# A change to a kernel

A Trainium2 kernel in Tile. Each change is traced through the code before it is run; then its result is given, and at the end why.

## The inputs

From the reference program:

~~~python
D_MODEL = 1024
BATCH = 1
SEQ = 1024
DEPTH = 1
GRID_W = 64
CTX_LEN = 256
SSD_HEADS = 16
SSD_HEAD_DIM = 64
SSD_INNER = SSD_HEADS * SSD_HEAD_DIM
SSD_GROUPS = 2
SSD_STATE = 128
SSD_CONV = 5
SSD_CHUNK = 128
SSD_XBC = SSD_INNER + 2 * SSD_GROUPS * SSD_STATE
SSD_COLS = SSD_XBC + 2 * SSD_HEADS
FFT_GROUPS = 4
FFT_GROUP_DIM = 128
FFT_WIDTH = FFT_GROUPS * FFT_GROUP_DIM
GMLP_GROUPS = 4
GMLP_GROUP_DIM = 128
GMLP_WIDTH = GMLP_GROUPS * GMLP_GROUP_DIM
GMLP_CHUNK = 128
N_BRANCH = 3
D_FF = 2816
FFN_CONV = 3
EPS = 1e-6
OFF_DT = SSD_XBC
OFF_Z = SSD_COLS
OFF_FFT = OFF_Z + SSD_INNER
OFF_GMLP = OFF_FFT + FFT_WIDTH
OFF_GATE = OFF_GMLP + 2 * GMLP_WIDTH
IN_COLS = OFF_GATE + N_BRANCH * D_MODEL
IN_SPLIT = (OFF_DT, OFF_Z, OFF_FFT, OFF_GMLP, OFF_GATE)
kernel_name = "hybrid_ssd_fnet_gmlp_convffn_dit"
_first_inputs = setup_inputs
_narrow_inputs = setup_inputs
~~~

The reference program's inputs, by name, type and shape:

~~~text
x: float32 [1, 1024, 1024]
c: float32 [1, 1024]
ctx: float32 [1, 256, 1024]
c_ctx: float32 [1024]
w_mod: float32 [1, 1024, 6144]
b_mod: float32 [1, 6144]
norm1_w: float32 [1, 1024]
w_in: float32 [1, 1024, 7200]
ssd_conv_w: float32 [1, 5, 1536]
ssd_conv_b: float32 [1, 1536]
ssd_a_log: float32 [1, 2, 16]
ssd_dt_bias: float32 [1, 2, 16]
ssd_d: float32 [1, 16]
ssd_norm_w: float32 [1, 1024]
gmlp_w_s: float32 [1, 4, 128, 128]
gmlp_b_s: float32 [1, 4, 128]
w_ssd_o: float32 [1, 1024, 1024]
w_fft_o: float32 [1, 512, 1024]
w_gmlp_o: float32 [1, 512, 1024]
w_out: float32 [1, 1024, 1024]
norm2_w: float32 [1, 1024]
ffn_w_up: float32 [1, 1024, 5632]
ffn_conv_w: float32 [1, 3, 5632]
ffn_conv_b: float32 [1, 5632]
ffn_w_down: float32 [1, 2816, 1024]
final_norm_w: float32 [1024]
~~~

## The kernel

This version passes the check below. Parts that the changes do not touch are left out, as marked.

~~~python
import math
from contextlib import ExitStack, nullcontext
import concourse.bass as bass
import concourse.tile as tile
from concourse import mybir
from concourse._compat import with_exitstack
F32 = mybir.dt.float32
F32R = mybir.dt.float32r
AF = mybir.ActivationFunctionType
ALU = mybir.AluOpType
AX = mybir.AxisListType
P = 128
# ... lines 13 to 17 left out
NCH = L // P
# ... lines 19 to 27 left out
def hybrid_block_kernel(ctx: ExitStack, tc: tile.TileContext, a, dbg=None):
    nc = tc.nc
    V, S, G, PE, SY = nc.vector, nc.scalar, nc.gpsimd, nc.tensor, nc.sync
    def pool(name, bufs=1, **kw):
# ... lines 32 to 39 left out
    dram = pool("dram", space=bass.MemoryType.DRAM)
    def ps_big(name):
        return psm.tile([P, 1024], F32, tag="mm", name=name)
    def ps_small(name, tag="c"):
        return pss.tile([P, 512], F32, tag=tag, name=name)
# ... lines 45 to 48 left out
    def bc(ap, shape):
        return ap.broadcast_to(shape)
# ... lines 51 to 57 left out
    ident, ones = cst[:, 0, :], cst[:, 1, :]
# ... lines 59 to 98 left out
    S.activation(sc_, cvec, AF.Tanh, scale=0.5)
# ... lines 100 to 102 left out
    S.activation(csp[:, :, 0:2], sc_, AF.Copy)
# ... lines 104 to 110 left out
    def wsplit(src, shape, name, lo_eng=None, raw=None):
# ... lines 112 to 114 left out
        r = wpool.tile([P, n], F32, tag="w", name=name + "r") if raw is None else raw
        h = wpool.tile([P, n], F32R, tag="w", name=name + "h")
        l = wpool.tile([P, n], F32R, tag="w", name=name + "l")
        if src is not None:
            SY.dma_start(r.rearrange("p (k c) -> p k c", k=shape[1]), src)
        S.activation(h, r, AF.Copy)
# ... lines 121 to 126 left out
    def mm3(outs, w, xs, nk, start=True, stop=True, k0=0):
        wh, wl = w
        for k in range(nk):
            xh, xl = xs(k0 + k)
            st, sp = start and k == 0, stop and k == nk - 1
            for o, sl in outs:
                PE.matmul(o, wh[:, k, :], xh[:, sl], start=st, stop=False)
            for o, sl in outs:
                PE.matmul(o, wh[:, k, :], xl[:, sl], start=False, stop=False)
            for o, sl in outs:
                last_op["mm"] = PE.matmul(o, wl[:, k, :], xh[:, sl], start=False, stop=sp)
    def f32(t):
        return t.bitcast(F32)
    def halves(ps):
        return [(ps[:, 0:512], slice(0, 512)), (ps[:, 512:1024], slice(512, 1024))]
    def split(src, hi, lo, lo_eng=None):
        S.activation(hi, src, AF.Copy)
        return (lo_eng or G).tensor_tensor(lo, src, hi.bitcast(F32), op=ALU.subtract)
    last_op = {}
    def rstd_bcast(ss, n, dim, out, diag, tags, name, scale=1.0):
# ... lines 147 to 150 left out
        for i, tg in enumerate(tags):
# ... lines 152 to 154 left out
            V.tensor_tensor(dg.rearrange("p (n c) -> p n c", n=m), bc(ident.unsqueeze(1), [P, m, P]),
                            bc(r_[:, 4 * i:4 * i + m].unsqueeze(2), [P, m, P]), op=ALU.mult)
            ps = ps_small(f"rb{name}{i}", tg)
            last_op["PE"] = PE.matmul(ps[:, 0:w_], ones, dg, start=True, stop=True)
            if out is not None:
                S.activation(out[:, 512 * i:512 * i + w_], ps[:, 0:w_], AF.Copy)
        return ps[:, 0:w_]
    def tok_sums(ps, src, n, c0=0):
        for t in range(n):
            PE.matmul(ps[:, c0 + t:c0 + t + 1], src[:, t * P:(t + 1) * P], ones[:, 0:1], start=True, stop=True)
    psx = ps_small("psx", "c")
# ... lines 166 to 175 left out
    tok_sums(psx, qx[0], NCH)
    ssx = psx[:, 0:NCH]
    rbx = tpool.tile([P, L], F32, tag="tmp", name="rbx", bufs=1)
    dgx = tpool.tile([P, L], F32, tag="zz", name="dgx", bufs=1)
    with tc.high_priority(offset=CHAIN):
        rstd_bcast(ssx, NCH, float(D), rbx, dgx, ("y", "c2"), "x")
    hch = ctxp.tile([P, KT, LC], F32R, name="hch")
    hcl = ctxp.tile([P, KT, LC], F32R, name="hcl")
    pssc = ps_small("pssc", "c")
# ... lines 185 to 191 left out
    for t in range(2):
        for k in range(2):
            PE.matmul(pssc[:, t:t + 1], qc[0][0][:, k, t * P:(t + 1) * P], ones[:, 0:1], start=k == 0, stop=k == 1)
# ... lines 195 to 198 left out
    psmod = ps_small("psmod", "t")
    mods = const.tile([P, KT, 2, 2], F32, name="mods")
    crow = [p_[0:4, 256:512] for p_ in (psmod, ps_small("psrow", "c"))]
    mrt = s2.tile([4, 2, 256], F32, tag="CT", name="mrow")
    mrow = [mrt[:, i, :] for i in range(2)]
    def mod_rows(k):
        for i in range(2):
            wm = wm0[k][i]
            wh = s2.tile([P, 4, 256], F32R, tag="BT", name=f"wmh{k}{i}")
            wl = s2.tile([P, 4, 256], F32R, tag="Bt", name=f"wml{k}{i}")
            S.activation(wh, wm, AF.Copy)
            (G if i == 0 and k > 1 else V).tensor_tensor(wl, wm, f32(wh), op=ALU.subtract)
            for r in range(4):
                for q in range(2):
                    PE.matmul(crow[k % 2], csp[:, 4 * i + r, :], (wh, wl)[q][:, r, :], start=i + r + q == 0,
# ... lines 214 to 216 left out
    Hr = [dram.tile([P, L], F32, name=f"Hr{k}") for k in range(KT)]
# ... lines 218 to 220 left out
    for k in range(KT):
        mod_rows(k)
        with tc.high_priority(offset=CHAIN):
            for s_ in range(2):
                o = 4 * k + 2 * s_
                PE.matmul(psmod[:, o:o + 2], mrow[k % 2][:, s_ * P:(s_ + 1) * P], sel, start=True, stop=True)
            V.tensor_tensor(mods[:, k], psmod[:, 4 * k:4 * k + 4].rearrange("p (s v) -> p s v", s=2),
                            bc(bmod[:, k:k + 9:8].unsqueeze(2), [P, 2, 2]), op=ALU.add)
            V.scalar_tensor_tensor(mods[:, k, 1], mods[:, k, 1], 1.0, bc(n1w[:, k:k + 1], [P, 2]),
# ... lines 230 to 244 left out
        S.activation(xk, xk, AF.Identity, bias=shl)
        with tc.issue_after(last_op["h"].ins):
            SY.dma_start(Hr[k], xk)
    with tc.issue_after(last_op["h"].ins):
        V.tensor_scalar(cw, cw, 0.5, None, op0=ALU.mult)
        V.tensor_scalar(cb_, cb_, 0.5, None, op0=ALU.mult)
        S.activation(aneg, aneg, AF.Exp)
# ... lines 252 to 255 left out
        S.activation(acc, ps, AF.Identity, bias=cb_[:, t:t + 1], scale=cw[:, t, 2:3])
# ... lines 257 to 261 left out
    def silu_half(dst, acc, tmp):
        S.activation(tmp, acc, AF.Tanh)
        V.scalar_tensor_tensor(dst, tmp, 1.0, acc, op0=ALU.add, op1=ALU.mult)
    def dt_chain(src, n, pl, nm, keep):
        w_ = n * 32
        psd = ps_small("psdt" + nm, "t")
        for t in range(n):
            PE.transpose(out=psd[:, t * 64:t * 64 + 64], in_=src[:, t * P:(t + 1) * P], identity=ident[0:64, 0:64])
# ... lines 270 to 273 left out
        V.tensor_tensor(u, p3[:, :, 0, :], bc(dtb.unsqueeze(1), sh), op=ALU.add)
        V.tensor_tensor(u, u, p3[:, :, 1, :], op=ALU.add)
        V.scalar_tensor_tensor(w, u, -1.0, u, op0=ALU.mult, op1=ALU.max)
        S.activation(w, w, AF.Exp, scale=-1.0)
# ... lines 278 to 289 left out
        V.tensor_tensor(la, dt, bc(aneg.unsqueeze(1), sh), op=ALU.mult)
        psc = ps_small("pscum" + nm, "c")
        pst = ps_small("pstot" + nm, "c2")
        pc3 = psc[:, 0:w_].rearrange("p (n h) -> p n h", n=n)
        PE.matmul(psc[:, 0:w_ // 2], mge, la[:, :, 0:16], start=True, stop=True)
        PE.matmul(psc[:, w_ // 2:w_], mle, la[:, :, 16:32], start=True, stop=True)
        PE.matmul(pst[:, 0:w_], ones, la.rearrange("p n h -> p (n h)"), start=True, stop=True)
# ... lines 297 to 302 left out
        pt3 = pst[:, 0:w_].rearrange("p (n h) -> p n h", n=n)
        V.tensor_tensor(wd, pt3, r, op=ALU.subtract)
        S.activation(wd, wd, AF.Exp)
        V.tensor_tensor(wd, wd, dt, op=ALU.mult)
        S.activation(et, pt3, AF.Exp)
        return dt, cum, wd, et, r
    Std = dram.tile([2, 2, P, 512], F32, name="Std")
    wdt = ctxp.tile([P, KT, 64], F32R, name="wdt")
    S.activation(wdt[:, :, 0:32], wdr, AF.Copy)
    G.tensor_tensor(wdt[:, :, 32:64], wdr, f32(wdt)[:, :, 0:32], op=ALU.subtract)
    def dt_mm(outs, xs):
        for k in range(KT):
            for q in range(2):
                for o, sl in outs:
                    PE.matmul(o, wdt[:, k, :], xs(k)[q][:, sl], start=k + q == 0, stop=k + q == KT)
    def ctx_dt():
        ps = ps_small("psdc", "y")
        dt_mm([(ps[0:64, 0:LC], slice(0, LC))], hc)
        s_ = ctxp.tile([64, LC], F32, tag="acc", name="dtc_s", bufs=2)
        S.activation(s_, ps[0:64, 0:LC], AF.Copy)
        _, _, wd, et, _ = dt_chain(s_, 2, ctxp, "c", ctxp)
        return wd, et
    def latent_dt():
        ps = [ps_small(f"psdl{q}", ("c", "c2")[q]) for q in range(2)]
        dt_mm([(ps[q][0:64, :], slice(512 * q, 512 * q + 512)) for q in range(2)], hx)
        s_ = tpool.tile([64, L], F32, tag="tmp", name="dt_s", bufs=1)
        for q in range(2):
            S.activation(s_[:, 512 * q:512 * q + 512], ps[q][0:64, :], AF.Copy)
        return dt_chain(s_, NCH, ddp, "l", sp)
    cm = []
    def ctx_post(t, ps):
        Xc, Bc = cm[0:2]
        acc_ = ctxp.tile([P, LC], F32, tag="acc", name=f"cacc{t}", bufs=2)
        tmp_ = ctxp.tile([P, LC], F32, tag="tmp", name=f"ctmp{t}", bufs=2)
        conv5(ps[:, 0:LC], LC, t, acc_)
        silu_half(acc_, acc_, tmp_)
        pst_ = ps_small(f"pstc{t}", "t")
        for i in range(2):
            PE.transpose(out=pst_[:, i * P:(i + 1) * P], in_=acc_[:, i * P:(i + 1) * P], identity=ident)
        pv = pst_[:, 0:2 * P].rearrange("p (c x) -> p c x", c=2)
        dst = Xc[:, :, t * P:(t + 1) * P] if t < 8 else Bc[:, :, t - 8, :]
        S.activation(dst, pv, AF.Copy)
    def ctx_tile(t, wt=None):
        wt = wt or win(T_XBC + t, f"wc{t}")
        ps = ps_small(f"psc{t}", ("y", "c")[t % 2])
        mm3([(ps[:, 0:LC], slice(0, LC))], wt, hc, KT)
        ctx_post(t, ps)
    def ctx_state(g):
        Xc, Bc, xws, st = cm
        for d_ in range(2):
            order = (0, 1) if d_ == 0 else (1, 0)
            o = d_ * 16 + g * 8
            pss_ = []
            for c in order:
                xw = xws[:, c].rearrange("p (h q) -> p h q", h=8)
                V.tensor_tensor(xw, Xc[:, c, g * 512:(g + 1) * 512].rearrange("p (h q) -> p h q", h=8),
                                bc(wdc[:, c, o:o + 8].unsqueeze(2), [P, 8, 64]), op=ALU.mult)
                p_ = ps_small(f"pS{g}{d_}{c}", "c" if c == order[0] else "c2")
                PE.matmul(p_, Bc[:, c, g, :], xws[:, c], start=True, stop=True)
                pss_.append(p_)
            V.tensor_tensor(st.rearrange("p (h q) -> p h q", h=8), pss_[0].rearrange("p (h q) -> p h q", h=8),
                            bc(etc_[:, order[1], o:o + 8].unsqueeze(2), [P, 8, 64]), op=ALU.mult)
            V.tensor_tensor(st, st, pss_[1], op=ALU.add)
            SY.dma_start(Std[d_, g], st)
    Xd = [dram.tile([NCH, P, 512], F32, name=f"Xd{g}") for g in range(2)]
    Ud = [dram.tile([P, L], F32, name=f"Ud{g}") for g in range(4)]
    Fd = [dram.tile([P, L], F32, name=f"Fd{g}") for g in range(4)]
    yacc, scr = {}, {}
    def xbc_mm(t, ctx_too=False):
        if t in wraw:
            with tc.high_priority(offset=PRE):
                wt = wsplit(None, [P, KT, P], f"wx{t}", raw=wraw[t])
        else:
            with tc.issue_after(last_op["hh"].ins):
                wt = win(T_XBC + t, f"wx{t}")
        ps = ps_big(f"psx{t}")
        mm3(halves(ps), wt, hx, KT)
        if not ctx_too:
            return ps, None
        pc = ps_small(f"psc{t}", "y")
        mm3([(pc[:, 0:LC], slice(0, LC))], wt, hc, KT)
        return ps, pc
    def xbc_post(t, ps, dst):
        ac = tpool.tile([P, L], F32, tag="acc", name=f"acc{t}")
        conv5(ps, L, t, ac)
        tm = tpool.tile([P, L], F32, tag="tmp", name=f"tmp{t}", bufs=1)
# ... lines 389 to 400 stand in the diff
        mm3(halves(ps), wt, hx, KT)
        f_ = tpool.tile([P, L], F32, tag="tmp", name=f"fs{g}", bufs=1)
        S.activation(f_, ps, AF.Copy)
        SY.dma_start(Fd[g], f_)
    def bc_tiles(g):
        return (s2.tile([P, L], F32, tag="BT", name=f"BT{g}"), s2.tile([P, NCH, P], F32, tag="Bt", name=f"Bt{g}"),
                s2.tile([P, L], F32, tag="CT", name=f"CT{g}"))
    def x_tile(g, i, ctx_too=False):
        t = 4 * g + i
        ps, pc = xbc_mm(t, ctx_too)
        ac = xbc_post(t, ps, None)
        if ctx_too:
            ctx_post(t, pc)
# ... lines 414 to 420 stand in the diff
        def filler():
            if fill:
# ... lines 423 to 429 stand in the diff
        yacc[g] = mpool.tile([P, 4, L], F32, tag="m", name=f"yacc{g}")
        for i in range(4):
# ... lines 432 to 444 stand in the diff
        rv = Rd[c, o:o + 8, :].rearrange("(i j) q -> j i q", j=2)
        for j in range(2):
            SY.dma_start(r[64 * j:64 * j + 64], rv[j].partition_broadcast(64))
        S.activation(r, r, AF.Exp)
        return r
    def y_view(g, c):
        return yacc[g][:, :, c * P:(c + 1) * P]
    def y_off(g, c, d_, st, CT, eng):
        ro = decay_rows(c, d_, g)
        po = ps_small(f"po{d_}{g}{c}", ("c", "c2")[d_])
        for i in range(4):
            PE.matmul(po[:, i * P:(i + 1) * P], st[:, i * P:(i + 1) * P], CT[:, c * P:(c + 1) * P],
                      start=True, stop=True)
        t = scr[d_, g][:, 0:512].rearrange("p (i q) -> p i q", i=4)
        V.tensor_tensor(t, po.rearrange("p (i q) -> p i q", i=4), ro, op=ALU.mult)
        yv = y_view(g, c)
        eng.tensor_tensor(yv, yv, t, op=ALU.add)
    def state_step(st, X, c, d_, g, Bt):
        o = d_ * 16 + g * 8
        xw = scr[d_, g][:, 512:1024].rearrange("p (h q) -> p h q", h=8)
        G.tensor_tensor(xw, X.rearrange("p (h q) -> p h q", h=8),
                        bc(wdl[:, c, o:o + 8].unsqueeze(2), [P, 8, 64]), op=ALU.mult)
        p_ = ps_small(f"pS{d_}{g}{c}", ("c", "c2")[d_])
        PE.matmul(p_, Bt[:, c, :], xw.rearrange("p h q -> p (h q)"), start=True, stop=True)
        ns = s2.tile([P, 512], F32, tag=f"st{d_}", name=f"st{d_}{g}{c}")
        G.tensor_tensor(ns.rearrange("p (h q) -> p h q", h=8), st.rearrange("p (h q) -> p h q", h=8),
                        bc(etl[:, c, o:o + 8].unsqueeze(2), [P, 8, 64]), op=ALU.mult)
        last_op["state"] = V.tensor_tensor(ns, ns, p_, op=ALU.add)
        return ns
    def xload(g, c, nm):
        X = s3.tile([P, 512], F32, tag="X" + nm, name=f"X{nm}{g}{c}", bufs=2 if nm == "f" else 1)
        SY.dma_start(X, Xd[g][c])
        return X
    def ssd_group(g, BT, Bt, CT):
        st0 = []
        for d_ in range(2):
            st0.append(s2.tile([P, 512], F32, tag=f"st{d_}", name=f"st{d_}{g}i"))
            SY.dma_start(st0[d_], Std[d_, g])
# ... lines 483 to 500 stand in the diff
            S.activation(cb, pcb[:, 0:P], AF.Copy)
# ... lines 502 to 515 stand in the diff
                V.tensor_tensor(w_, eb.rearrange("p (h q) -> p h q", h=4), bc(cb.unsqueeze(1), [P, 4, P]), op=ALU.mult)
                for h in range(4):
                    hd = (4 * hg + h) * 64
                    j = h % 2
                    i = 2 * hg + h // 2
                    PE.matmul(py[64 * j:64 * j + 64, i * P:(i + 1) * P], X[:, hd:hd + 64], w_[:, h, :],
                              start=True, stop=True)
            yv = y_view(g, c)
            V.tensor_tensor(yv, py.rearrange("p (i q) -> p i q", i=4), yv, op=ALU.add)
            if c < NCH - 1:
                stf = state_step(stf, X, c, 0, g, Bt)
            cb = NCH - 1 - c
            y_off(g, cb, 1, stb, CT, V)
            if cb > 0:
                Xb = xload(g, cb, "b")
                stb = state_step(stb, Xb, cb, 1, g, Bt)
    gi = bc_tiles(0)
    BT, Bt, CT = gi
    psb8, pc8 = xbc_mm(8, True)
    dtl, ncum, wdl, etl, cums = latent_dt()
    xbc_post(8, psb8, BT)
    cmt = mpool.tile([P, 4, L], F32, tag="m", name="ctxm")
    cm += [cmt[:, 0:2, :], cmt[:, 2, 0:512].rearrange("p (c g q) -> p c g q", c=2, g=2),
           cmt[:, 3, :].rearrange("p (c q) -> p c q", c=2), cmt[:, 2, 512:1024]]
    ctx_post(8, pc8)
    tok_major(BT, "b0", Bt, ("t", "c2"))
    with tc.issue_after(last_op["mm"].ins):
        psb10 = xbc_mm(10)[0]
# ... lines 544 to 550 stand in the diff
    S.activation(lds, lds, AF.Ln)
    V.tensor_tensor(lds, lds, cums, op=ALU.subtract)
    for i in range(4):
        PE.transpose(out=psr[:, i * P:(i + 1) * P],
                     in_=(cums, lds)[i // 2][:, 4 * (i % 2):4 * (i % 2) + 4, :].rearrange("p c h -> p (c h)"),
                     identity=ident)
    pr4 = psr.rearrange("p (i q) -> p i q", i=4)
    Rs_ = ddp.tile([P, 2, P], F32, tag="ul", name="Rs_")
    S.activation(Rs_, pr4[:, 0:2], AF.Copy)
    SY.dma_start(Rd.rearrange("(i c) h q -> (c h) i q", i=2), Rs_)
    for j in range(2):
        rh = ddp.tile([P, 2, P], F32R, tag=("rl", "t2l")[j], name=f"rh{j}")
        rl = ddp.tile([P, 2, P], F32R, tag=("ql", "lal")[j], name=f"rl{j}")
# ... lines 564 to 570 stand in the diff
        for t in ts:
            ctx_tile(t)
        if i == 1:
            wdc, etc_ = ctx_dt()
    for g in range(2):
        ctx_state(g)
    ctxp.release()
    ddp.release()
    s3 = pool("s3", bufs=2, side="right")
    neg = s3.tile([P, 2, P], F32, name="neg", bufs=1)
    V.tensor_scalar(neg, msk, -1.0, 1e30, op0=ALU.add, op1=ALU.mult)
    Rt = s3.tile([P, L], F32R, name="Rt", bufs=1)
# ... lines 583 to 588 stand in the diff
        V.tensor_scalar(fcb[:, 0:NFF], fcb[:, 0:NFF], 0.5, None, op0=ALU.mult)
        V.tensor_scalar(ssdn, ssdn, 0.5, None, op0=ALU.mult)
    gi = group_in(1, [lambda g=g: f_tile(g) for g in range(4)])
    ssd_group(1, *gi)
    s3.release()
    Sg = [[dram.tile([P, L], F32, name=f"Sg{b}{d}") for d in range(8)] for b in range(3)]
    Gm = [dram.tile([P, L], F32, name=f"Gm{g}") for g in range(4)]
    Uf = [dram.tile([P, NE + NO], F32, name=f"Uf{i}") for i in range(5)]
    psq = [ps_small("psq0", "t"), None]
    def gelu(ps, dst, nm):
        x2 = tpool.tile([P, L], F32, tag="acc", name="x2" + nm)
        S.activation(x2, ps, AF.Square)
        G.tensor_scalar(x2, x2, 0.044715, 1.0, op0=ALU.mult, op1=ALU.add)
        V.tensor_tensor(x2, x2, ps, op=ALU.mult)
        S.activation(x2, x2, AF.Tanh, scale=0.5 * GELU_C)
        V.scalar_tensor_tensor(dst, x2, 1.0, ps, op0=ALU.add, op1=ALU.mult)
    def u_tile(g):
        wt = win(T_U + g, f"wu{g}")
        ps = ps_big(f"psu{g}")
        mm3(halves(ps), wt, hx, KT)
        u_ = tpool.tile([P, L], F32, tag="tmp", name=f"us{g}", bufs=1)
        gelu(ps, u_, f"u{g}")
        SY.dma_start(Ud[g], u_)
    def z_tile(g, i, qz):
        t = 4 * g + i
        wt = win(T_Z + t, f"wz{t}")
        ps = ps_big(f"psz{t}")
        mm3(halves(ps), wt, hx, KT)
        th = tpool.tile([P, L], F32, tag="acc", name=f"th{t}")
        last_op["z"] = S.activation(th, ps, AF.Tanh, scale=0.5)
        V.scalar_tensor_tensor(th, th, 1.0, ps, op0=ALU.add, op1=ALU.mult)
        yv = yacc[g][:, i, :]
        V.tensor_tensor(yv, yv, th, op=ALU.mult)
        if i == 0:
            S.activation(qz, yv, AF.Square)
            return
        q = tpool.tile([P, L], F32, tag="tmp", name=f"yq{t}", bufs=1)
        S.activation(q, yv, AF.Square)
        (G if i % 2 else V).tensor_tensor(qz, qz, q, op=ALU.add)
        if i == 3:
            tok_sums(psq[g], qz, NCH)
    def y_norm(g, tags):
        rb = tpool.tile([P, L], F32, tag="zz", name=f"rby{g}", bufs=1)
        dg = tpool.tile([P, L], F32, tag="tmp", name=f"dgy{g}", bufs=1)
        rstd_bcast(psq[g][:, 0:NCH], NCH, 512.0, rb, dg, tags, f"y{g}", scale=0.25)
        for i in range(4):
            yv = yacc[g][:, i, :]
            V.scalar_tensor_tensor(yv, yv, ssdn[:, 4 * g + i:4 * g + i + 1], rb, op0=ALU.mult, op1=ALU.mult)
    qz = s2.tile([P, L], F32, tag="BT", name="qz0")
    for i in range(4):
        z_tile(0, i, qz)
    s2.release()
    sp.release()
    mkp.release()
    for g in range(4):
        u_tile(g)
    y_norm(0, ("c", "c2"))
    NEO = NE + NO
    gp = pool("gp", bufs=2, side="right")
    fp = pool("fp", side="right")
    tabc = fp.tile([P, P], F32, name="tabc")
    SY.dma_start(tabc, a["tabc"])
    fT = []
    for g in range(4):
        f_ = fp.tile([P, L], F32, name=f"fT{g}", tag="fT", bufs=2)
        SY.dma_start(f_, Fd[g])
        fT.append(f_)
    tabs = []
    for cs in range(2):
        tb = fp.tile([P, 4, NEO], F32, name=f"tab{cs}", tag="tab", bufs=2)
        SY.dma_start(tb, a["tabl"][cs].rearrange("l p k -> p l k"))
        tabs.append(tb)
    tp = fp.tile([P, 4, 2, 4, 64], F32, name="tp")
    tm_ = fp.tile([P, 4, 2, 4, 64], F32, name="tm")
    for g in range(4):
        psF = [ps_small(f"psF{g}{i}", ("c", "c2")[i]) for i in range(2)]
        for l_ in range(NCH):
            PE.matmul(psF[l_ // 4][:, (l_ % 4) * P:(l_ % 4 + 1) * P], fT[g][:, l_ * P:(l_ + 1) * P], tabc,
                      start=True, stop=True)
        c1 = fp.tile([P, 512], F32, name=f"c1{g}", tag="c1", bufs=2)
        S.activation(c1, psF[0], AF.Copy)
# ... lines 670 to 672 left out
        last_op["F"] = V.tensor_tensor(tm_[:, :, :, g, :], cv, pv, op=ALU.subtract)
    tpf = tp.rearrange("p l s g c -> p l (s g c)")
    tmf = tm_.rearrange("p l s g c -> p l (s g c)")
    for u in (0, 1, 4, 2, 3):
# ... lines 677 to 679 left out
        for par, (tt, c0, n) in enumerate(((tpf, 0, NE), (tmf, NE, NO))):
            ps = ps_small(f"psU{u}{par}", ("c", "c2")[par])
            for i in range(4):
                lh = tt[:, i, u * P:(u + 1) * P] if u < 4 else tt[:, i, 256:512:64]
                PE.matmul(ps[0:M, 0:n], lh, tabs[cs][:, i, c0:c0 + n], start=(i == 0), stop=(i == 3))
            S.activation(uh[0:M, c0:c0 + n], ps[0:M, 0:n], AF.Copy)
        SY.dma_start(Uf[u][0:M], uh[0:M])
    fp.release()
    def v_front(g, tag="zz"):
# ... lines 689 to 693 left out
        ps = ps_big(f"psv{g}")
# ... lines 695 to 702 left out
    def v_back(g, v_, wsT, bsb):
        vt = tpool.tile([P, NCH, P], F32, tag="tmp", name=f"vt{g}", bufs=1)
        with tc.high_priority(offset=CRIT):
            tok_major(v_, f"v{g}", vt)
            u_ = tpool.tile([P, L], F32, name=f"uT{g}", tag="acc")
            SY.dma_start(u_, Ud[g])
            for i in range(2):
                ps2 = ps_small(f"psgm{g}{i}", "y")
                for c in range(4):
                    PE.matmul(ps2[:, c * P:(c + 1) * P], vt[:, 4 * i + c, :], wsT, start=True, stop=True)
                V.scalar_tensor_tensor(vt[:, 4 * i:4 * i + 4, :], ps2.rearrange("p (c q) -> p c q", c=4), 0.5,
                                       bc(bsb.unsqueeze(1), [P, 4, P]), op0=ALU.mult, op1=ALU.add)
# ... lines 715 to 720 left out
    psq[1] = ps_small("psq1", "c")
# ... lines 722 to 727 left out
    HB = 512
    HS = (slice(0, HB), slice(HB, L))
# ... lines 730 to 738 left out
    def bt_pair(nm, in_x=None):
        i = bt_n[0] % 14
        bt_n[0] += 1
        p_, th_, tl_ = (xp, "x", "x") if (i < 6 if in_x is None else in_x) else (hpool, "h", "h")
        return (p_.tile([P, 2, HB], F32R, tag=th_, name="bh" + nm), p_.tile([P, 2, HB], F32R, tag=tl_, name="bl" + nm))
    def b_tiles(kh, nm, order=ORDER, in_x=None):
        B = {p: [] for p in ORDER}
        T = []
        for i, (p, k) in enumerate((p, k) for p in order for k in range(kh)):
            if i % 2 == 0:
                T.append(bt_pair(f"{nm}{i // 2}", None if in_x is None else p in in_x))
            h, l = T[-1]
            B[p].append((h[:, i % 2, :], l[:, i % 2, :]))
        if order is not ORDER:
            T = {p: T[2 * i:2 * i + 2] for i, p in enumerate(order)}
        return B, T
    def build(src, kh, nm, e1=None, e2=None):
# ... lines 756 to 783 left out
    def weight_tools(src0, src1, kh, nm, on_v=()):
# ... lines 785 to 789 left out
        def s_(q, x, y, op, t=None):
            t = t if t is not None else wx.tile([P, n], F32, tag="ws", name=f"S{q}{nm}", bufs=3)
            V.tensor_tensor(t, x, y, op=op)
            return t
        def put(p, ap):
            t = wpool.tile([P, 2, n], F32R, tag="w", name=f"w{p}{nm}")
            S.activation(t[:, 0, :], ap, AF.Copy)
# ... lines 797 to 799 left out
    def prod(o, w, Bp, kh, first):
        for k in range(kh):
            xh, xl_ = Bp[k]
            PE.matmul(o, w[:, 0, k, :], xh, start=first and k == 0, stop=False, skip_group_check=not first)
            PE.matmul(o, w[:, 0, k, :], xl_, start=False, stop=False, skip_group_check=not first)
            last_op["PE2"] = PE.matmul(o, w[:, 1, k, :], xh, start=False, stop=k == kh - 1,
# ... lines 806 to 823 left out
    def keep(dst, ps):
        with tc.high_priority(offset=CRIT):
            S.activation(dst, ps, AF.Copy)
# ... lines 827 to 829 left out
    def unit_steps(src0, src1, kh, B, consume, nm, side=None, on_v=()):
        w = seven_weights(src0, src1, kh, nm, on_v)
        def add(o, x, y):
            ins = unit_add(o, x, y)
            if side is not None:
# ... lines 835 to 844 left out
        Z = ps_small("z" + nm, ("c", "c2")[un[0] % 2])
# ... lines 846 to 859 left out
        if side is not None:
# ... lines 861 to 865 left out
    def sum_steps(src0, src1, kh, B, consume, nm, on_v=()):
# ... lines 867 to 875 left out
        Z = ps_small("z" + nm, ("c", "c2")[un[0] % 2])
# ... lines 877 to 891 left out
    def run_units(units):
# ... lines 893 to 895 left out
        while cur is not None:
            next(cur)
            nxt = next(units, None)
            if nxt is not None:
# ... lines 900 to 902 left out
    def last_two(args, first, on_v=()):
        st = []
        for src0, src1, kh, B, consume, nm in args:
# ... lines 906 to 912 left out
            Z = ps_small("z" + nm, ("c", "c2")[un[0] % 2])
# ... lines 914 to 932 left out
        for (src0, src1, kh, B, consume, nm), (Z, Y, p1, u2, u3) in zip(args, st):
# ... lines 934 to 975 left out
    def early_steps(src0, src1, kh, B, consume, nm, tags):
# ... lines 977 to 987 left out
        with tc.high_priority(offset=CRIT):
            S.activation(p1, X, AF.Copy)
# ... lines 990 to 998 left out
        W = ps_small("w" + nm, tags[0])
# ... lines 1000 to 1008 left out
        Z = ps_small("z" + nm, tags[1])
# ... lines 1010 to 1027 left out
    def sum_by_halves(src0, src1, kh, B, consume, nm, on_v=()):
# ... lines 1029 to 1062 left out
        Z = ps_small("z" + nm, ("c", "c2")[un[0] % 2])
# ... lines 1064 to 1080 left out
    for k in range(4):
# ... lines 1082 to 1085 left out
        def diff(q, x, y, o=None):
            o = o if o is not None else wx.tile([P, HB], F32, tag="ws", name=f"H{q}{k}", bufs=3)
# ... lines 1088 to 1114 left out
    def modulation():
# ... lines 1116 to 1118 left out
        S.activation(ct, cr, AF.Tanh, scale=0.5)
        crp = [ps_small(f"crp{i}", ("t", "y")[i]) for i in range(2)]
# ... lines 1121 to 1168 left out
    def wpair(src, nm, raw=None):
        if raw is None:
# ... lines 1171 to 1173 left out
        S.activation(t[:, 0, :], raw, AF.Copy)
# ... lines 1175 to 1197 left out
    for d in PAIRS:
# ... lines 1199 to 1209 left out
        pb = [ps_small(f"pb{d}{i}", ("c", "c2")[i]) for i in range(2)]
        for par, n in enumerate((NE, NO)):
            o, q = [(pa[par][:, 0:n], slice(0, n))], [(pb[par][:, 0:n], slice(0, n))]
            uk = lambda k: (Uh[par][k], Ul[par][k])
            mm3(o, (wh[:, 0:2], wl[:, 0:2]), uk, 2, stop=False)
            mm3(o, (w64h[:, ds].unsqueeze(1), w64l[:, ds].unsqueeze(1)),
# ... lines 1216 to 1218 left out
        S.activation(bs[:, 0:NE], pb[0][:, 0:NE], AF.Copy)
        S.activation(bs[:, NE:NEO], pb[1][:, 0:NO], AF.Copy)
# ... lines 1221 to 1235 left out
    for i, d in enumerate(PAIRS):
# ... lines 1237 to 1245 left out
        p_, th_, tl_ = (hpool, "h", "h") if d < 4 else (xp, "x", "x")
        mh[d] = p_.tile([P, L], F32R, tag=th_, name=f"mh{d}")
        ml[d] = p_.tile([P, L], F32R, tag=tl_, name=f"ml{d}")
        split(mview(d), mh[d], ml[d], V)
    xl = [mpool.tile([P, 4, L], F32, tag="m", name=f"xl{i}") for i in range(2)]
    Xs = [dram.tile([P, L], F32, name=f"Xs{d}") for d in range(8)]
# ... lines 1252 to 1266 left out
    def part_norm(qs, n, nm, tags, rb, dg):
        ps = ps_small("pn" + nm, tags[0])
# ... lines 1269 to 1271 left out
        ss = const.tile([P, NCH], F32, name=f"ss{nm}", tag="ssy", bufs=2)
# ... lines 1273 to 1330 left out
    def conv3(ps, t, ac):
        S.activation(ac, ps, AF.Identity, bias=fcb[:, t:t + 1], scale=fcw[:, t, 1:2])
        p3, a3 = ps.rearrange("p (r w) -> p r w", w=64), ac.rearrange("p (r w) -> p r w", w=64)
# ... lines 1334 to 1337 left out
    Gd = [dram.tile([P, 8, HB], F32, name=f"Gd{i}") for i in range(NFF // 2)]
    gts, aas = {}, {}
    def up_unit(j, early=None):
        def consume(r, h, src, spare):
# ... lines 1342 to 1347 left out
            else:
                ac = aa[:, HS[h]]
                conv3(src, j, ac)
                th = tpool.tile([P, HB], F32, tag="zz", name=f"ft{j}{h}", bufs=1)
                S.activation(th, ac, AF.Tanh)
                V.scalar_tensor_tensor(ac, th, 1.0, ac, op0=ALU.add, op1=ALU.mult)
# ... lines 1354 to 1359 left out
    pre = [up_unit(j, (("t", "c"), ("c2", "y"))[j]) for j in range(2)]
    for u in pre:
        next(u)
    with tc.issue_after(last_op["PE"].ins):
# ... lines 1364 to 1408 left out
    for ci, kc in enumerate(FF_CHUNKS[:-1]):
# ... lines 1410 to 1412 left out
        for i in range(0, len(seq), 2):
# ... lines 1414 to 1418 left out
            p_, th_, tl_ = (xp, "x", "x") if i < 8 and ci < 3 else (hpool, "h", "h")
            h_ = p_.tile([P, 2, HB], F32R, tag=th_, name=f"gh{ci}{i}")
            l_ = p_.tile([P, 2, HB], F32R, tag=tl_, name=f"gl{ci}{i}")
            for q in range(m):
                B[seq[i + q][0]].append((h_[:, q, :], l_[:, q, :]))
            split(r[:, 0:m, :], h_[:, 0:m, :], l_[:, 0:m, :], G if i % 6 == 4 else V)
# ... lines 1425 to 1465 left out
    def last_norm(i):
# ... lines 1467 to 1469 left out
        with tc.high_priority(offset=CHAIN):
            rbf[i] = (rb, part_norm(sums[i], n, f"f{i}", ("t", ("y", "c", "c2")[i]), None, dg))
    def last_out(i):
        rb, ps = rbf[i]
        hs = SEG[i]
        S.activation(rb, ps, AF.Copy)
        g0 = 4 if i == 0 else 6
        for k in (*range(g0, 8), *range(g0)):
            xv = xlv(k, hs, xf)
            if k >= g0:
                S.activation(xv, xv, AF.Copy, scale=nfw[:, k:k + 1])
                G.tensor_tensor(xv, xv, rb, op=ALU.mult)
            else:
                last_op["out"] = V.scalar_tensor_tensor(xv, xv, nfw[:, k:k + 1], ps, op0=ALU.mult, op1=ALU.mult)
            if k % 2:
                SY.dma_start(a["out"][k - 1:k + 1, :, hs].rearrange("k p t -> p k t"),
                             xf[k // 4][:, k % 4 - 1:k % 4 + 1, hs])
    def staggered(n):
        for i in range(n + len(tail) - 1):
            for q in range(n):
                if 0 <= i - q < len(tail):
                    next(tail[i - q])
    staggered(3)
    last_products(0)
    last_norm(0)
    staggered(2)
    last_out(0)
    with tc.issue_after(last_op["PE2"].ins):
        last_products(1)
    last_norm(1)
    last_products(2)
    with tc.issue_after(last_op["V"].ins), tc.issue_after(last_op["S"].ins):
        last_out(1)
    with tc.issue_after(last_op["out"].ins):
        last_norm(2)
    last_out(2)
    s1p.release()
    tpool.release()
    xp.release()
    wx.release()
    hpool.release()
    mpool.release()
    wpool.release()
    const.release()
    psb.release()
    pss.release()
    dram.release()
def _blocks(w, k):
    n = w.shape[1] // P
    return w.reshape(k, P, n, P).transpose(2, 1, 0, 3)
def _cols(v):
    return v.reshape(-1, P).T
def _tables():
    import numpy as np
    q = np.arange(P)
    m = np.arange(64)
    ang = 2.0 * np.pi * (np.outer(q, m) % P) / P
    tabc = np.concatenate([np.cos(ang), np.sin(ang)], axis=1)
    tabc[:, 0] = 0.5
    tabc[:, 64] = 1.0 - 2.0 * (q % 2)
    tabc /= math.sqrt(L * P)
    l_ = np.arange(512)
    k_ = np.concatenate([np.arange(0, 513, 2), [512], np.arange(1, 512, 2)])
    ang = 2.0 * np.pi * (np.outer(l_, k_) % L) / L
    tabl = np.stack([np.cos(ang), np.sin(ang)], axis=0).reshape(2, 4, P, k_.size)
    i = np.arange(P)
    cst = np.stack([np.eye(P), np.ones((P, P)), i[:, None] <= i[None, :], i[:, None] >= i[None, :]], axis=1)
    f = np.float32
    return tabc.astype(f), tabl.astype(f), cst.astype(f)
def prepare(i):
    import numpy as np
    i = {k: np.asarray(v) for k, v in i.items()}
    w_in = i["w_in"][0]
    tabc, tabl, cst = _tables()
    r = {}
    r["cvec"] = np.stack([i["c"][0].reshape(KT, P).T, i["c_ctx"].reshape(KT, P).T], axis=2)
    r["ctxT"] = i["ctx"][0].T.reshape(KT, P, LC)
    r["xT"] = i["x"][0].T.reshape(KT, P, L)
    r["consts"] = cst
    r["tabc"], r["tabl"] = tabc, tabl
    ind = np.zeros((4, 32, 8, P), np.float32)
# ... lines 1551 to 1556 stand in the diff
    r["crow"] = i["c"][0]
    r["bmod"] = _cols(i["b_mod"][0])
    r["n1w"], r["n2w"], r["nfw"] = (_cols(v) for v in (i["norm1_w"][0], i["norm2_w"][0], i["final_norm_w"]))
    r["convw"] = i["ssd_conv_w"][0].reshape(5, 12, P).transpose(2, 1, 0)
    r["convb"] = _cols(i["ssd_conv_b"][0])
    r["ssdd"] = _cols(np.repeat(i["ssd_d"][0], 64))
    r["ssdn"] = _cols(i["ssd_norm_w"][0])
    r["fconvw"] = i["ffn_conv_w"][0].reshape(3, 44, P).transpose(2, 1, 0)
    r["fconvb"] = _cols(i["ffn_conv_b"][0])
    r["dtbias"] = i["ssd_dt_bias"][0].reshape(32)
    r["alog"] = i["ssd_a_log"][0].reshape(32)
    r["win"] = np.concatenate([_blocks(w_in[:, 0:1536], KT), _blocks(w_in[:, 1568:], KT)], axis=0)
    r["wdt"] = w_in[:, 1536:1568].reshape(KT, P, 32).transpose(1, 0, 2)
    r["wso"] = _blocks(i["w_ssd_o"][0], KT)
    r["wgo"] = _blocks(i["w_gmlp_o"][0], 4)
    r["wout"] = _blocks(i["w_out"][0], KT)
    m = np.arange(64)
    wf = i["w_fft_o"][0].reshape(4, P, D)
    rows = np.stack([wf[:, m], wf[:, (P - m) % P]], axis=0)
    rows = rows.reshape(2, 2, 2 * 64, 8, P)
    r["wfo"] = rows.transpose(3, 2, 0, 1, 4)
    r["w64"] = wf[:, 64]
    r["wsT"] = i["gmlp_w_s"][0].transpose(0, 2, 1)
    r["bs"] = i["gmlp_b_s"][0]
    r["wup"] = _blocks(i["ffn_w_up"][0], KT)
    order, j0 = [], 0
    for kc in FF_CHUNKS:
        order += list(range(j0, j0 + kc, 2)) + list(range(j0 + 1, j0 + kc, 2))
        j0 += kc
    r["wdn"] = _blocks(i["ffn_w_down"][0], NFF)[:, :, order, :]
    return {k: np.ascontiguousarray(v) for k, v in r.items()}
def kernel(**inputs):
    import concourse.bacc as _bacc
    from concourse.bass_utils import run_bass_kernel_spmd as _run
    nc = _bacc.Bacc("TRN2", target_bir_lowering=False, num_devices=1)
    arrays, aps = {}, {}
    for name, v in prepare(inputs).items():
        arrays[f"in_{name}_dram"] = v
        aps[name] = nc.dram_tensor(f"in_{name}_dram", v.shape, mybir.dt.from_np(v.dtype), kind="ExternalInput").ap()
    aps["out"] = nc.dram_tensor("out_0_dram", (KT, P, L), F32, kind="ExternalOutput").ap()
    with tile.TileContext(nc, schedule_with_timeline_sim=True) as tc:
        hybrid_block_kernel(tc, aps)
    r = _run(nc, [arrays], core_ids=[0])
    return r.results[0]["out_0_dram"].reshape(D, L).T.reshape(1, L, D)
~~~

## The check

Each version is built for the chip and then run in the instruction-level simulator with its race detector on. The run must end, and the outputs must be finite and agree with the reference within bounds. A version can fail by a data race, a semaphore race, a deadlock, NaN or inf, wrong values, a read of memory that it has not written, or a refusal by the build. The simulator fills memory that was never written with NaN and refuses most reads of bytes that still belong to an earlier tile. Tile gives a tile its slot at its first write; tiles of one tag take their slots in the order in which the code first writes them, while other ready work may be reordered; a deadlock over slots is found when the kernel is built. The race detector takes semaphore waits and drains, with what follows from them, as order. Queue order serves between TensorE's matmuls and transposes, except in the row-tile case below; on another engine it does not order a compute instruction's write after an earlier compute instruction's read, whatever the distance. It also counts as data races, when nothing orders them, two engines on one PSUM bank and 32-partition quadrant, reads included; two matmuls from different row tiles of one tiling mode into one bank and quadrant; and two Pool instructions in which different Q7 cores both read or both write the same 16 partitions, the cores being counted from each operand's start partition. A wait on an engine's compute instruction covers its earlier compute instructions. Most reads of SBUF or PSUM bytes last written under another tensor's name are refused, padding included.

## Change 1, to the kernel above

~~~diff
--- before.py
+++ after.py
@@ -389,12 +389,16 @@
         silu_half(ac if dst is None else dst, ac, tm)
         return ac
     def tok_major(src, nm, dst, tags=("t", "t")):
+        pb = ps_big(f"pst{nm}") if tags is None else None
         for i in range(2):
-            p_ = ps_small(f"pst{nm}{i}", tags[i])
+            p_ = ps_small(f"pst{nm}{i}", tags[i]) if tags else pb[:, 512 * i:512 * i + 512]
             for c in range(4):
                 PE.transpose(out=p_[:, c * P:(c + 1) * P], in_=src[:, (4 * i + c) * P:(4 * i + c + 1) * P],
                              identity=ident)
-            S.activation(dst[:, 4 * i:4 * i + 4, :], p_.rearrange("p (c x) -> p c x", c=4), AF.Copy)
+            if tags:
+                S.activation(dst[:, 4 * i:4 * i + 4, :], p_.rearrange("p (c x) -> p c x", c=4), AF.Copy)
+        if not tags:
+            S.activation(dst, pb.rearrange("p (c x) -> p c x", c=8), AF.Copy)
     def f_tile(g):
         wt = win(T_F + g, f"wf{g}")
         ps = ps_big(f"psf{g}")
@@ -414,7 +418,7 @@
         y = yacc[g]
         S.activation(y[:, i, :], ac, AF.Copy, scale=ssdd[:, t:t + 1])
         xt_ = tpool.tile([P, NCH, P], F32, tag="tmp", name=f"xt{t}", bufs=1)
-        tok_major(ac, f"x{t}", xt_, ("t", "c2" if ctx_too else "t"))
+        tok_major(ac, f"x{t}", xt_, ("t", "c2") if ctx_too else None)
         SY.dma_start(Xd[g].rearrange("c p x -> p c x")[:, :, i * P:(i + 1) * P], xt_)
     def group_in(g, fill=()):
         fill = list(fill)
@@ -423,7 +427,7 @@
                 fill.pop(0)()
         BT, Bt, CT = bc_tiles(g)
         xbc_post(8 + g, xbc_mm(8 + g)[0], BT)
-        tok_major(BT, f"b{g}", Bt)
+        tok_major(BT, f"b{g}", Bt, None)
         filler()
         xbc_post(10 + g, xbc_mm(10 + g)[0], CT)
         filler()
@@ -432,13 +436,16 @@
             x_tile(g, i)
             filler()
         return BT, Bt, CT
-    def quad(c, d_):
-        return 32 * (2 * (c % 2) + d_)
-    def exponents(E, c, d_, hg, Lt):
-        q = quad(c, d_)
-        o = E[:, 512 * d_:512 * d_ + 512]
-        PE.matmul(o, Lt[q:q + 18, c // 2, :], Rt[q:q + 18, 512 * hg:512 * hg + 512], start=False, stop=True,
+    def exponents(E, c, d_, hg):
+        S.activation(E.rearrange("p (h q) -> p h q", h=4), bc(neg[:, d_].unsqueeze(1), [P, 4, P]), AF.Copy)
+        PE.matmul(E, Lt[c // 2 % 2][:, 2 * (c % 2) + d_, :], Rt[:, 512 * hg:512 * hg + 512], start=False, stop=True,
                   skip_group_check=True)
+    def load_rows(c, g):
+        for d_ in range(2):
+            i = 2 * (c % 2) + d_
+            SY.dma_start(f32(Lt[c // 2 % 2])[32 * i:32 * i + 16, i, :],
+                         Rr[1][c, 2 * d_ + g].rearrange("l h q -> (l h) q"))
+            SY.dma_start(f32(Rt)[32 * i + 16:32 * i + 18], Rr[0][c, 2 * d_ + g].rearrange("l h q -> l (h q)"))
     def decay_rows(c, d_, g):
         r = s3.tile([P, 4, P], F32, tag="ro", name=f"ro{d_}{g}{c}")
         o = d_ * 16 + g * 8
@@ -483,18 +490,9 @@
         stf, stb = st0
         scr[0, g] = tpool.tile([P, L], F32, tag="zz", name=f"scr0{g}", bufs=1)
         scr[1, g] = s3.tile([P, L], F32, tag="scr", name=f"scr1{g}", bufs=1)
-        Lt = s3.tile([P, 4, P], F32R, tag="Lt", name=f"Lt{g}", bufs=1)
-        S.activation(Lt, bc(ones.unsqueeze(1), [P, 4, P]), AF.Copy)
-        for c in range(2):
-            for d_ in range(2):
-                for l_ in range(2):
-                    q, o = quad(c, d_) + 8 * l_, d_ * 16 + g * 8
-                    SY.dma_start(f32(Lt)[q:q + 8], Rr[1][l_, c::2, o:o + 8, :].rearrange("c h q -> h c q"))
         for c in range(NCH):
             X = xload(g, c, "f")
-            for d_ in range(2):
-                q, o = quad(c, d_), d_ * 16 + g * 8
-                SY.dma_start(f32(Rt)[q + 16:q + 18], Rr[0][:, c, o:o + 8, :].rearrange("l h q -> l (h q)"))
+            load_rows(c, g)
             pcb = ps_small(f"pcb{g}{c}", "c")
             PE.matmul(pcb[:, 0:P], BT[:, c * P:(c + 1) * P], CT[:, c * P:(c + 1) * P], start=True, stop=True)
             cb = s3.tile([P, P], F32, tag="cb", name=f"cb{g}{c}")
@@ -502,14 +500,12 @@
             y_off(g, c, 0, stf, CT, G)
             py = ps_small(f"py{g}{c}", "y")
             for hg in range(2):
-                E = ps_big(f"E{g}{c}{hg}")
-                for d_ in range(2):
-                    S.activation(E[:, 512 * d_:512 * d_ + 512].rearrange("p (h q) -> p h q", h=4),
-                                 bc(neg[:, d_].unsqueeze(1), [P, 4, P]), AF.Copy)
-                    exponents(E, c, d_, hg, Lt)
-                ef = s3.tile([P, 512], F32, tag="ef", name=f"ef{g}{c}{hg}")
-                eb = E[:, 512:1024]
-                S.activation(ef, E[:, 0:512], AF.Exp)
+                ef = s3.tile([P, 512], F32, tag="ef", name=f"ef{g}{c}{hg}", bufs=1)
+                E = ps_small(f"F{g}{c}{hg}", "t")
+                exponents(E, c, 0, hg)
+                S.activation(ef, E, AF.Exp)
+                eb = ps_small(f"E{g}{c}{hg}", "t")
+                exponents(eb, c, 1, hg)
                 S.activation(eb, eb, AF.Exp)
                 V.tensor_tensor(eb, ef, eb, op=ALU.add)
                 w_ = s3.tile([P, 4, P], F32, tag="G", name=f"G{g}{c}{hg}")
@@ -544,7 +540,7 @@
     xbc_post(10, psb10, CT)
     n2w, nfw, ssdd, ssdn, fcw, fcb = late_consts()
     Rd = dram.tile([NCH, 32, P], F32, name="Rd")
-    Rr = [dram.tile([2, NCH, 32, P], F32, name=f"Rr{i}") for i in range(2)]
+    Rr = [dram.tile([NCH, 4, 2, 8, P], F32, name=f"Rr{i}") for i in range(2)]
     psr = ps_small("psr")
     lds = ddp.tile([P, NCH, 32], F32, name="lds", tag="w" + "l")
     V.tensor_scalar(lds, dtl, 1e-37, None, op0=ALU.max)
@@ -564,7 +560,8 @@
         S.activation(rh, pr4[:, 2 * j:2 * j + 2], AF.Copy)
         V.tensor_tensor(rl, pr4[:, 2 * j:2 * j + 2], f32(rh), op=ALU.subtract)
         for q, t in enumerate((rh, rl)):
-            SY.dma_start(Rr[j][q].rearrange("(i c) h q -> (c h) i q", i=2), f32(t))
+            for i in range(2):
+                SY.dma_start(Rr[j][4 * i:4 * i + 4, :, q], f32(t)[:, i, :])
     yacc[0] = mpool.tile([P, 4, L], F32, tag="m", name="yacc0")
     for i, ts in enumerate(((9,), (4, 5), (6,), (7,))):
         x_tile(0, i, True)
@@ -583,6 +580,12 @@
     ind = s3.tile([P, L], F32, tag="scr", name="ind", bufs=1)
     SY.dma_start(ind, a["ind"])
     S.activation(Rt, ind, AF.Copy)
+    Lt = [s3.tile([P, 4, P], F32R, name=f"Lt{i}", bufs=1) for i in range(2)]
+    ltc = s3.tile([P, 4, P], F32, tag="ef", name="ltc", bufs=1)
+    SY.dma_start(ltc, a["ltc"])
+    for i in range(2):
+        S.activation(Lt[i], ltc, AF.Copy)
+    PE.matmul(ps_small("E0", "t"), Lt[0][:, 0, :], Rt[:, 0:512], start=True, stop=True)
     ssd_group(0, *gi)
     with tc.issue_after(last_op["state"].ins):
         V.tensor_scalar(fcw[:, 0:NFF, :], fcw[:, 0:NFF, :], 0.5, None, op0=ALU.mult)
@@ -1551,6 +1554,10 @@
     for h in range(8):
         ind[:, [h, h + 8], h] = 1.0
     r["ind"] = ind.reshape(P, L)
+    ltc = np.zeros((4, 32, 4, P), np.float32)
+    for q in range(4):
+        ltc[q, 16:18, q] = 1.0
+    r["ltc"] = ltc.reshape(P, 4, P)
     wm = i["w_mod"][0]
     r["wmod0"] = wm[:, 0:2048].reshape(KT, P, 2, KT, P).transpose(3, 1, 0, 2, 4).reshape(KT, P, KT, 2 * P)
     r["wmod1"] = wm[:, 2048:].reshape(D, 4, KT, P).transpose(1, 2, 3, 0)
~~~

### Trace

1. Hunks in order.
   - `tok_major`: with `tags` None, both halves go into one `ps_big` tile (tag "mm", two banks), copied out by one activation.
   - `x_tile` and `group_in`: pass None outside the context case.
   - `exponents`: seed and matmul on a one-bank tile, contraction now over 128 partitions. `load_rows` is new and `quad` is gone.
   - `ssd_group`: the per-group `Lt` and its loads leave. `F` and `E` tiles use tag "t", and `ef` gets bufs=1.
   - `Rr`: shape becomes [NCH,4,2,8,P], filled by eight DMAs instead of four.
   - Setup: `Lt0`, `Lt1`, `ltc` (tag "ef") and a matmul into `E0` (tag "t").
   - `prepare`: input `ltc`.

2. `tok_major` with None. For i=0, columns 0 to 511 of `pb` lie in the first bank, and for i=1, 512 to 1023 lie in the second. Each transpose writes 128 fp32 columns, so none crosses a bank. The copy reads [P,8,128] into `dst`, which is [P,NCH,P] with NCH=1024/128=8. `f_tile` already reads a whole "mm" tile with one activation. The last transpose precedes the copy by a tile dependency, so PE and ScalarE do not meet in a bank. The two calls with explicit tags still take the old branch.

3. Can the "mm" slots form a cycle? In `x_tile(1,i)`, `psx` is finished by `conv5` into `ac`, then `pb` is written from `ac`, then the next `xbc_mm` writes. Each tile's readers need only earlier tiles, even with one slot. No cycle arises.

4. The seeded accumulation is the sharp place. `exponents` writes the mask by ScalarE and then issues `start=False`. The Trainium skill's PSUM page says such a matmul adds only where the written bit is set, and that ScalarE writes do not set bits. Which bits does the "t" bank carry? The last users before the groups are the `pst_` transposes of `ctx_post`, covering 256 columns, so columns 256 to 511 may be clear.
   The new `PE.matmul(ps_small("E0", "t"), Lt[0][:, 0, :], Rt[:, 0:512], start=True, stop=True)` covers 512 columns and 128 partitions, so it sets every bit in its bank. It stands before `ssd_group(0, *gi)`, and tiles of one tag are first written in code order, so it precedes `F000`.

5. Does anything clear those bits later? In group 0 the "t" users are `F` and `E`, all with `start=False`. `pcb`, `po`, `p_` and `py` use c, c2 and y. Between the groups, `group_in(1)` formerly used ("t","t"); it now uses "mm" for both `b1` and the four x tiles. Fillers `f_tile` use "mm". So group 1 finds the bits set. `psq0` takes "t" only after group 1.
   One `E0` serves one bank. The slot count of "t" stands in left-out lines. Four small tags at one bank plus two "mm" slots of two banks would make eight, but that total is not printed.

6. Slots inside the loop, c=0, hg=0: `F000` is seeded, receives the matmul and is read by Exp into `ef`. `E000` needs only that Exp. It is seeded, accumulated, exponentiated, added with `ef` on VectorE, and read into `w_`. `F001` waits for that. `ef` with one slot waits for the add. The same chain holds at c=4 and at c=7, hg=1. Waits point backwards only. `ltc` holds the "ef" slot before that and is read by two activations, so it frees. VectorE's add takes only one PSUM input, `eb`, with `ef` in SBUF.

7. Full contraction. `ltc[q, 16:18, q] = 1.0` gives slice q ones in partitions 32q+16 and 32q+17, zero elsewhere. For c=0, d=0: i=0, partitions 0 to 15 of slice 0 get l,h rows. `Rt` has ones at rows h and h+8 in block h, and rows 16,17 get the row data. The sum is hi+lo of the column term plus hi+lo of the row term, as before.
   Do other quadrants contribute? For c=1, d=1, i=3: slice 3 is zero outside partitions 96 to 113, so the other `Rt` rows are multiplied by zero. Those rows were all written by `S.activation(Rt, ind, AF.Copy)` and later hold finite transposed values. No NaN enters.

8. Buffer reuse. c=0,1 use `Lt[0]`, c=2,3 use `Lt[1]`, c=4,5 `Lt[0]` again, c=7 `Lt[1]` slices 2,3. `load_rows` and `exponents` use the same `c // 2 % 2` and the same i. At c=1 the DMA writes `Rt` rows 80,81 and 112,113, which c=0's matmul also reads now. That is a write after a read inside a tracked tile, hence a wait, and the content does not matter under zero weights. At c=2 rows 16,17 are replaced after c=0's matmuls. For g=1 the 16 data rows are overwritten and the ones rows are untouched, so dropping the per-group reset loses nothing.

9. `Rr` indexing. Source partition is (c h32), with h32 = 16d+8g+h. The destination `Rr[j][4 * i:4 * i + 4, :, q]` is [4,4,8,128], its second index being h32//8 = 2d+g. Reading uses `[c, 2 * d_ + g]`, giving [2,8,128], rearranged to [16,128] or [2,1024]. For i=1, c=7: partition 96+h32 lands at c index 7. Contents agree, and q=0 is hi, q=1 lo, matching l.

10. Would the DMA be refused for [4,4,8,128] against [128,128]? Element counts are both 16384. Destination strides are 8192, 2048, 128 and 1; the first two merge, leaving [16,8,128]. The DMA page chooses engines from each side's own slowest dim and mentions DMAs whose sides are split differently, so unequal splits exist. Partition steps on the SBUF side stay in dim 0. Whether the builder demands equal printed shapes is not shown, so this stays a residual doubt.

11. Ordering of `Rr`: DRAM tiles are tracked, so `load_rows` waits for the writing DMAs. The four writes per j cover disjoint (i,q) parts, together everything read.

12. Space: `Lt` grows from 2 to 4 KiB and `ef` falls from 4 to 2 KiB, a net of zero. `ltc` shares "ef". Names `Lt0` and `Lt1` give separate slots. The 18-row tiles at different partitions are gone, so row tiles no longer meet.

13. Weighing: no printed line gives a fault. The riskiest access is the `start=False` matmul onto the ScalarE seed in bank "t". It is closed by the `E0` matmul over 512 columns together with `tok_major(..., None)` keeping transposes off that bank. Remaining doubts are the unseen "t" slot count and the shape rule of the `Rr` DMA. The forecast is that it should pass.

Verdict before the run: it passes the check (chance of passing: 82 in 100).

### Result

The version passed the check. It also gave the right result on a Trainium2 chip.

## Why change 1 passed

A near version produced NaN or inf:

~~~text
NonfiniteError: dt.float32@F000_1728_set:[[512, 128], [1, 512]]_acted has 22124 nonfinite elements, 33.758544921875%
~~~

From that version to this one:

~~~diff
--- before.py
+++ after.py
@@ -390,10 +390,14 @@
         return ac
     def tok_major(src, nm, dst, tags=("t", "t")):
+        pb = ps_big(f"pst{nm}") if tags is None else None
         for i in range(2):
-            p_ = ps_small(f"pst{nm}{i}", tags[i])
+            p_ = ps_small(f"pst{nm}{i}", tags[i]) if tags else pb[:, 512 * i:512 * i + 512]
             for c in range(4):
                 PE.transpose(out=p_[:, c * P:(c + 1) * P], in_=src[:, (4 * i + c) * P:(4 * i + c + 1) * P],
                              identity=ident)
-            S.activation(dst[:, 4 * i:4 * i + 4, :], p_.rearrange("p (c x) -> p c x", c=4), AF.Copy)
+            if tags:
+                S.activation(dst[:, 4 * i:4 * i + 4, :], p_.rearrange("p (c x) -> p c x", c=4), AF.Copy)
+        if not tags:
+            S.activation(dst, pb.rearrange("p (c x) -> p c x", c=8), AF.Copy)
     def f_tile(g):
         wt = win(T_F + g, f"wf{g}")
@@ -415,5 +419,5 @@
         S.activation(y[:, i, :], ac, AF.Copy, scale=ssdd[:, t:t + 1])
         xt_ = tpool.tile([P, NCH, P], F32, tag="tmp", name=f"xt{t}", bufs=1)
-        tok_major(ac, f"x{t}", xt_, ("t", "c2" if ctx_too else "t"))
+        tok_major(ac, f"x{t}", xt_, ("t", "c2") if ctx_too else None)
         SY.dma_start(Xd[g].rearrange("c p x -> p c x")[:, :, i * P:(i + 1) * P], xt_)
     def group_in(g, fill=()):
@@ -424,5 +428,5 @@
         BT, Bt, CT = bc_tiles(g)
         xbc_post(8 + g, xbc_mm(8 + g)[0], BT)
-        tok_major(BT, f"b{g}", Bt)
+        tok_major(BT, f"b{g}", Bt, None)
         filler()
         xbc_post(10 + g, xbc_mm(10 + g)[0], CT)
@@ -582,4 +586,5 @@
     for i in range(2):
         S.activation(Lt[i], ltc, AF.Copy)
+    PE.matmul(ps_small("E0", "t"), Lt[0][:, 0, :], Rt[:, 0:512], start=True, stop=True)
     ssd_group(0, *gi)
     with tc.issue_after(last_op["state"].ins):
~~~

The delicate place is `exponents`: ScalarE copies the mask `neg` into a tile of tag "t", then `PE.matmul(E, ...)` runs with `start=False`. The skill's PSUM page gives the rule: such a matmul adds only where the written bit is set, overwrites where it is clear, and ScalarE never sets bits.

A first matmul or fp32 transpose clears the bits of its whole bank on the quadrants it writes (here all four) and sets only its own columns there. The last "t" tile before group 0 is `pst_` of `ctx_post`; its second 128-column transpose likely leaves one 128-column block set and three clear. The matmul into `E0` with `start=True` over 512 columns and 128 partitions sets all of them. In group 1, `tok_major` with `None` keeps its transposes in "mm", so "t" stays set.

The near version lacks both. Its message names F000, with 22124 of 65536 elements nonfinite. Where the mask is overwritten, Exp likely overflows. A triangle without its diagonal has 8128 entries; two blocks give 16256, too few, and three give 24384, enough. The missing `E0` line explains F000. Group 1 without the `tok_major` change but with `E0` was not run.

The earlier kernel seeded "mm" tiles, whose preceding `mm3(halves(ps), ...)` set 512 columns in each bank.

The trace in hindsight. The forecast was right. Steps 4 and 5 decided it: `E0` sets the bits, and `None` keeps transposes off "t".

Step 4 undercounts with "covering 256 columns, so columns 256 to 511 may be clear": the second transpose clears the bank again, so 384 columns lose their bits, columns 0 to 127 included. The near version's 22124 exceeds the 16256 that two blocks can give. The conclusion is unaffected, since `E0` covers 512.

The other recounted numbers hold: eight `Rr` DMAs, 16384 elements each, `Rt` rows 80, 81, 112, 113, and net zero bytes. The "t" slot count in step 5 rested on left-out lines and the DMA shapes in step 10 on a doubt; the pass settles that the build accepts the shapes and that one `E0` is enough.

To carry over. When a ScalarE-seeded `start=False` matmul moves to another PSUM tag, check that the bank's previous TensorE writes left bits set on every column used, counting each 128-column transpose as clearing the whole bank first on the quadrants it writes, before every group that uses it.
